# A change to a kernel

A Trainium2 kernel in raw Bass. Each change is traced through the code before it is run; then its result is given, and at the end why.

## The inputs

From the reference program:

~~~python
D_MODEL = 1024
BATCH = 1
SEQ = 1024
DEPTH = 1
DEC_BATCH = 8
DEC_SEQ = 4
PAST_LEN = 256
PAGE_SIZE = 128
HEAD_DIM = 64
W_FOX = D_MODEL // 4
W_NSA = D_MODEL // 4
W_HG = D_MODEL // 2
H_FOX = W_FOX // HEAD_DIM
H_NSA = W_NSA // HEAD_DIM
DK_HG = 128
DV_HG = 128
H_HG = W_HG // DV_HG
N_NSA_BRANCH_KV = 6
P_IN = 3 * W_FOX + H_FOX + W_NSA + N_NSA_BRANCH_KV * HEAD_DIM + 3 * H_NSA + 2 * H_HG * DK_HG + 2 * W_HG
Q_BLOCK = 128
FOX_FGATE_BIAS = 4.0
CMP_LEN = 32
CMP_STRIDE = 16
CMP_HIDDEN = 128
SLC_LEN = 64
SLC_TOPN = 16
N_LOCAL_FORCED = 2
WINDOW = 512
N_BUCKETS = 32
MAX_DIST = 128
HG_CHUNK = 64
N_EXPERTS = 16
N_GROUPS = 4
E_PER_GROUP = N_EXPERTS // N_GROUPS
TOPK = 2
D_EXPERT = 256
ALPHA = (2 * DEPTH) ** 0.25
BETA = (8 * DEPTH) ** -0.25
EPS = 1e-5
NEG = -1e30
BIG = 1e30
TINY = 1e-30
F32 = jnp.float32
kernel_name = 'hybrid_fox_nsa_hgrn2_grouped_moe_step'
~~~

The reference program's inputs, by name, type and shape:

~~~text
x_prompt: float32 [1, 1024, 1024]
x_sample: float32 [8, 4, 1024]
cache_fox_kv: float32 [1, 20, 128, 2, 4, 64]
cache_fox_logf: float32 [1, 20, 128, 4]
cache_nsa_kv: float32 [1, 20, 128, 4, 64]
state_nsa_win: float32 [1, 8, 256, 2, 64]
state_hgrn: float32 [1, 8, 4, 128, 128]
page_table: int32 [8, 2]
ln_in_g: float32 [1024]
ln_in_b: float32 [1024]
w_in: float32 [1, 1024, 3472]
b_in: float32 [1, 3472]
hg_lb_logits: float32 [1, 512]
hg_norm_g: float32 [1, 128]
nsa_cmp_w1: float32 [1, 2, 32, 64, 128]
nsa_cmp_w2: float32 [1, 2, 128, 64]
nsa_cmp_pe: float32 [1, 2, 32, 64]
rel_bias_table: float32 [32, 4]
w_out: float32 [1, 1024, 1024]
ln1_g: float32 [1, 1024]
ln1_b: float32 [1, 1024]
router_w: float32 [1024, 16]
router_bias: float32 [16]
exp_w1: float32 [1, 16, 1024, 256]
exp_w3: float32 [1, 16, 1024, 256]
exp_w2: float32 [1, 16, 256, 1024]
ln2_g: float32 [1, 1024]
ln2_b: float32 [1, 1024]
~~~

## The kernel

This version passes the check below. Parts that the changes do not touch are left out, as marked.

~~~python
import math
from contextlib import ExitStack
import numpy as np
import concourse.bass as bass
from concourse import mybir
F32 = mybir.dt.float32
I32 = mybir.dt.int32
ALU = mybir.AluOpType
ACT = mybir.ActivationFunctionType
AXX = mybir.AxisListType.X
P = 128
D = 1024
NC = D // P
SEQ = 1024
DB, DS = 8, 4
NS = DB * DS
NTOK = SEQ + NS
NT = 9
PAST, PAGE = 256, 128
NP = PAST // PAGE
H, HD = 4, 64
WIN, NCMP, NCMPS = 512, 63, 15
NE, FE = 16, 256
TILES = NE + (2 * NTOK - NE) // P
# ... lines 25 to 27 left out
MASKED = -1e30
FLOOR = -1e29
TINY = 1e-30
# ... lines 31 to 33 left out
FQ, FK, FV, FF, NQ, NKV, NG, HQ, HF, HI, HG = 0, 256, 512, 768, 772, 1028, 1412, 1424, 1936, 2448, 2960
P_IN = 3472
SLCW, WINW = 1151, 767
STRIPW = SLCW + WINW
SK = PAST + NS
SKC = SK + NCMPS
def rows(t):
# ... lines 41 to 43 left out
CONST = {}
def shape_constants():
    parts, at = [], 0
    def put(name, a):
        nonlocal at
        full = np.zeros((P, a.shape[1]), np.float32)
        full[:a.shape[0]] = a
        CONST[name] = (at, a.shape[1])
        parts.append(full)
        at += a.shape[1]
    i = np.arange(P)
    put("ident", np.eye(P))
# ... lines 56 to 62 stand in the diff
    oh = np.zeros((P, SKC))
    for c in range(SKC):
        for q in range(DS):
# ... lines 66 to 83 left out
    put("steps", np.tile(np.arange(NT) * float(P), (P, 1)))
    put("tiles", np.tile(np.arange(TILES) * 1.0, (P, 1)))
    put("token", (np.arange(NT)[None, :] * P + i[:, None] < NTOK))
    put("iota16", np.tile(np.arange(16) - 99.0, (P, 1)))
# ... lines 88 to 106 left out
        self.sems, self.count, self.at = {}, {}, {}
# ... lines 108 to 118 left out
class Engine:
    def __init__(self, ev, e, name):
        self.ev, self.e, self.name, self.jobs = ev, e, name, {}
    def stage(self, name):
        self.key = f"{name}_by_{self.name}"
    def at(self, event):
        key, n = self.ev.known[event] if self.ev.known else ("counting", 1)
        return self.ev.sem(key), n
    def own(self):
        return self.ev.sem(self.last), self.ev.count[self.last]
    def done(self, *events):
        self.last = self.key
        return self.ev.add(self.key, 1, events)
# ... lines 132 to 142 stand in the diff
        return self.at(("filled", ring, self.jobs.get(ring, -1) + 1))
    def job(self, ring):
        return self.bank(ring)
    def drained(self, ring, *events):
        return self.done(("drained", ring, self.jobs[ring]), *events)
# ... lines 148 to 151 left out
def program(nc, ctx, I, O_, known):
# ... lines 153 to 158 stand in the diff
        def __init__(self, at):
            self.at = at
        def take(self, n, *shape, dt=F32):
            a = arena[:, self.at:self.at + n]
            self.at += n
            assert self.at <= 53200, self.at
            if dt is not F32:
                a = a.bitcast(dt)
            if len(shape) == 1:
                a = a.rearrange("p (a b) -> p a b", a=shape[0])
            if len(shape) == 2:
                a = a.rearrange("p (a b c) -> p a b c", a=shape[0], b=shape[1])
            return a
    def skew(base, offset, *dims):
        return bass.AP(base.tensor, base.offset + offset, [list(base.ap[0])] + [list(d) for d in dims])
    z = Zone(0)
    consts = z.take(CW)
    C = {n: consts[:, a:a + w] for n, (a, w) in CONST.items()}
    ident, ones = C["ident"], C["ones"]
    ln_g, ln_b = z.take(D), z.take(D)
    eps_col = z.take(1)
    stats, mv, rstd = z.take(NT * 12, NT), z.take(NT * 2, NT), z.take(NT)
# ... lines 181 to 191 stand in the diff
    w2d = z.take(2 * P)
    X1 = Zone(body).take(NT * D, NT)
    tail = 53200 - 2 * 4096 - NC * NTOK
    z = Zone(tail)
# ... lines 196 to 199 left out
    hk, hb, hs, qe, ke = (z.take(NTOK) for _ in range(5))
    HZ, HQs, HY = ([z.take(NTOK) for _ in range(2)] for _ in range(3))
    lev = [z.take(NTOK) for _ in range(2)]
    AT, ATs, Sall, KeT = z.take(SEQ, 8), z.take(NS), z.take(9 * P, 9), z.take(9 * P, 9)
# ... lines 204 to 225 stand in the diff
    tabX, pt_sb = early.take(H), early.take(16, dt=I32)
    assert early.at <= top
# ... lines 228 to 240 left out
    Wo = Zone(z.at).take(NC * D, NC)
# ... lines 242 to 260 left out
    for h in range(H):
        w_blocks.append([(0, HQ + h * P, P), (P, HF + h * P, P), (2 * P, HG + h * P, P)])
    w_blocks.append([x for h in range(H) for x in ((h * P, FQ + h * HD, HD), (h * P + HD, NQ + h * HD, HD))])
# ... lines 264 to 277 stand in the diff
            ("x0_loaded", "x1_loaded", "w0_loaded", "w1_loaded", "w2_loaded", "w3_loaded", "xt_filled", "xt_by_act", "xt_by_vec", "gu_filled", "exp_done",
             "silu_steps", "hidden_done", "ht_filled", "ht_done", "dn_filled", "y_by_act", "y_by_vec", "y0_stored", "y1_stored")}
    x_rows = nc.dram_tensor("x_rows", (SLOTS, D), F32, kind="Internal").ap()
    y_rows = nc.dram_tensor("y_rows", (SLOTS, D), F32, kind="Internal").ap()
# ... lines 282 to 288 left out
    def expert_of(e, k):
        at = bass.ds(k, 1)
        expert = e.value_load(ek_int[0:1, at], min_val=0, max_val=NE - 1)
        half = e.value_load(par_int[0:1, at], min_val=0, max_val=2)
# ... lines 293 to 296 left out
        for dst, src in ((Wgu[:, bass.ds(half * NC, NC), 0:FE], I["exp_w1"]), (Wgu[:, bass.ds(half * NC, NC), FE:], I["exp_w3"]),
                         (Wd[:, bass.ds(half * 2, 2), :], I["exp_w2"])):
            e.dma_start(dst, src[0, one].rearrange("e (c p) f -> p (e c) f", p=P), cond=fresh).then_inc(msem[f"w{b}_loaded"], 16)
    @block.sync
    def _(e):
        E = Engine(ev, e, "sync")
# ... lines 303 to 324 left out
        for h in range(H):
            load_w(2 + h)
            if h:
                e.wait_ge(*E.at(("hgrn done", h - 1)))
# ... lines 329 to 336 stand in the diff
        e.wait_ge(*E.at(("states stored", H - 1)))
        e.dma_start(tab33[0:32, :], I["rel_bias_table"]).then_inc(*E.moved("tab_in"))
        e.dma_start(tab33[32:33, :], I["masked_row"]).then_inc(*E.moved("tab_in"))
        e.dma_start(onehot[0:33, :], I["bucket_rows"]).then_inc(*E.moved("tab_in"))
        load_w(7)
        for h in range(H):
            e.wait_ge(*E.at(("strip rows", h)))
            e.dma_start(strip_rows[h], strip_tmp).then_inc(*E.moved("strip_out", ("strip stored", h)))
# ... lines 345 to 353 stand in the diff
        e.dma_start(w2[:, :, 0:64], I["nsa_cmp_w2"][0].rearrange("k x d -> x k d")).then_inc(*E.moved("cmp_in"))
        e.dma_start(pe_sb[0:32, :].rearrange("l (k d) -> l k d", k=2), I["nsa_cmp_pe"][0].rearrange("k l d -> l k d")).then_inc(*E.moved("cmp_in"))
        e.dma_start(pt_sb[0:1, :], I["page_table"].rearrange("b j -> (b j)").rearrange("(a n) -> a n", a=1)).then_inc(*E.moved("table_in"))
        for q in range(DS):
# ... lines 358 to 364 left out
        for n in range(DB * NP):
            page = page_of(n)
            bb, jj = n // NP, n % NP
            e.dma_start(Nc[:, bb, jj, :], nkp[bass.ds(page, 1)].rearrange("a p x -> p (a x)")).then_inc(*E.moved("cache_in"))
# ... lines 369 to 376 stand in the diff
        for n in range(DB * NP):
# ... lines 378 to 384 stand in the diff
        e.dma_start(ln_b, bcast(I["ln1_b"][0], D)).then_inc(*E.moved("ln1_in"))
        e.wait_ge(*E.at("projected out"))
        e.dma_start(rw, I["router_w"].rearrange("(c p) n -> p c n", p=P)).then_inc(*E.moved("router_in"))
        e.dma_start(rbias, bcast(I["router_bias"], NE)).then_inc(*E.moved("router_in"))
# ... lines 389 to 419 left out
    def _(e):
        E = Engine(ev, e, "tensor")
        E.banks = banks
        mm = e.matmul
        E.stage("p1")
        e.wait_ge(*E.at("consts_in"))
        for t in range(NT):
            e.wait_ge(*E.at(("x normal", t)))
            r = rows(t)
            for half in range(2):
                ring = "act" if half else "vec"
# ... lines 431 to 462 left out
        for part in PROJECTION:
# ... lines 464 to 567 left out
        bk = E.bank("vec")
# ... lines 569 to 580 left out
        bk = E.bank("vec")
        mm(bk[:, 0:NCMP], w2d[:, 0:P], gx[:, 0:NCMP], start=True, stop=True).then_inc(*E.filled("vec"))
        e.wait_ge(*E.free("vec"))
        bk = E.bank("vec")
        mm(bk[:NCMP, 0:64], gx[:, NCMP:2 * NCMP], w2[:, 1, 0:64], start=True, stop=True).then_inc(*E.filled("vec"))
        def decay_rows(h):
            for g in range(2):
                e.wait_ge(*E.free("vec"))
                bk = E.bank("vec")
                for c in range(4):
# ... lines 591 to 646 stand in the diff
        e.wait_ge(*E.at("cache_in"))
        for b in range(DB):
            e.wait_ge(*E.free("vec"))
            bk = E.bank("vec")
            for c in range(2):
                for j in range(NP):
                    last = e.transpose(bk[:, (2 * c + j) * P:(2 * c + j + 1) * P], Nc[:, b, j, 64 * c:64 * c + P], ident)
            last.then_inc(*E.filled("vec"))
            e.wait_ge(*E.free("vec"))
            bk = E.bank("vec")
# ... lines 657 to 668 stand in the diff
            bk = E.bank("act")
# ... lines 670 to 674 left out
        bk = E.bank("vec")
        for j, src in enumerate((fkv8[:NS, 0:P], fkv8[:NS, P:2 * P], nkvg8[:NS, 64:192], nkvg8[:NS, 256:384])):
# ... lines 677 to 681 left out
        bk = E.bank("vec")
# ... lines 683 to 689 left out
        bk = E.bank("vec")
        mm(bk[:, 0:SKC], TX, C["s_onehot"], start=True, stop=True).then_inc(*E.filled("vec"))
        e.wait_ge(*E.free("vec"))
        bk = E.bank("vec")
# ... lines 694 to 704 left out
        bk = E.bank("vec")
        mm(bk[:, 0:120], w2d[:, 0:P], gx[:, 0:120], start=True, stop=True).then_inc(*E.filled("vec"))
        e.wait_ge(*E.free("vec"))
        bk = E.bank("vec")
# ... lines 709 to 714 left out
        bk = E.bank("vec")
# ... lines 716 to 728 left out
        bk = E.bank("vec")
# ... lines 730 to 745 left out
        bk = E.bank("vec")
# ... lines 747 to 755 left out
        bk = E.bank("vec")
        mm(bk[:64, 0:P], nkvg8[:NS, 192:256], PTs[1][:NS, 2, :], start=True, stop=False)
        mm(bk[:64, 0:P], nkvg8[:NS, 320:384], PTs[2][:NS, 2, :], start=False, stop=False)
        for b in range(DB):
# ... lines 760 to 762 left out
                mm(bk[:64, o], Wc[:, b, j, 64:128], PTs[2][:, j, o], start=False, stop=False)
# ... lines 764 to 770 stand in the diff
        def turn_x1(t):
            e.wait_ge(*E.at(("x1", t)))
            r = rows(t)
            for half in range(2):
                ring = "act" if half else "vec"
# ... lines 776 to 779 left out
                last.then_inc(*E.filled(ring, ("x1 read", t)))
        for t in range(NT):
            r = rows(t)
            for half in range(2):
# ... lines 784 to 791 stand in the diff
                    turn_x1(x)
        for t in GROUPS[-1]:
            turn_x1(t)
        e.wait_ge(*E.at("x1T by act"))
# ... lines 796 to 798 left out
        bk = E.bank("vec")
# ... lines 800 to 806 left out
        bk = E.bank("vec")
# ... lines 808 to 827 left out
        def gate_up(k, b, w4):
            half = e.value_load(par_int[0:1, bass.ds(k, 1)], min_val=0, max_val=2)
# ... lines 830 to 838 left out
        def down(k, b):
            half = e.value_load(par_int[0:1, bass.ds(k, 1)], min_val=0, max_val=2)
# ... lines 841 to 867 left out
    def _(e):
        E = Engine(ev, e, "scalar")
        E.banks = banks
# ... lines 871 to 880 left out
        def transposed(dst, tag, tiles=range(NT)):
# ... lines 882 to 890 left out
        def projected(h, part):
            for m, (a, n) in part:
                dst = (HQs, HZ, HY)[m][h % 2]
# ... lines 894 to 903 left out
        for part in PROJECTION:
# ... lines 905 to 949 left out
        e.wait_ge(*E.at("bcolq ready"))
        for h in range(H):
# ... lines 952 to 959 stand in the diff
            for a in range(0, STRIPW, 512):
# ... lines 961 to 967 stand in the diff
        e.wait_ge(*E.own())
        act(LF, LF, ACT.Exp, scale=-1.0).then_inc(*E.done())
        e.wait_ge(*E.own())
        act(LF, LF, ACT.Ln, bias=1.0).then_inc(*E.done("fox softplus"))
        E.stage("p3")
        for t in range(8):
            e.wait_ge(*E.full("act"))
            bk = E.job("act")
            e.copy(KT[0:64, :, t * P:(t + 1) * P], bk[0:64].rearrange("p (c n) -> p c n", c=4)).then_inc(*E.drained("act", "KT by act"))
        def gelu_exp(n, tag):
            e.wait_ge(*E.at((tag, "inner")))
# ... lines 979 to 1010 stand in the diff
            e.copy(FKT[:, :, b, :], bk.rearrange("p (c n) -> p c n", c=2)).then_inc(*E.drained("act", "sample keys by act"))
        gelu_exp(240, "sample cmp hidden")
# ... lines 1013 to 1019 left out
        act(rs, rs, ACT.Exp, scale=-1.0).then_inc(*E.done("router exp"))
# ... lines 1021 to 1059 left out
    def _(e):
        E = Engine(ev, e, "vector")
        E.banks = banks
        tt, ts, stt, cp = e.tensor_tensor, e.tensor_scalar, e.scalar_tensor_tensor, e.tensor_copy
# ... lines 1064 to 1092 left out
        def transposed(dst, tag, tiles=range(NT)):
# ... lines 1094 to 1118 left out
        for h in range(H):
# ... lines 1120 to 1201 left out
            tt(oTh[:, h, :], oraw, hy, ALU.mult).then_inc(*E.done(("hgrn done", h)))
        E.stage("p2b")
# ... lines 1204 to 1210 stand in the diff
            r = rows(t)
            e.wait_ge(*E.full("vec"))
            bk = E.job("vec")
            dst = fkv[:, t, :] if t < 8 else fkv8[:NS]
            tt(dst, bk[:r], b_fkv[:r], ALU.add).then_inc(*E.drained("vec", ("fkv", t), "fkv ready"))
        e.memset(tmp9, 0.0).then_inc(*E.done())
        for t in range(NT):
# ... lines 1218 to 1220 left out
            dst = nkvg[:, t, :] if t < 8 else nkvg8[:NS]
            tt(dst, bk[:r, 0:400], b_nkvg[:r], ALU.add).then_inc(*E.drained("vec", ("nkvg", t), "nkvg ready"))
        e.wait_ge(*E.own())
        for src, dst in ((nkvg, tmp9[:, 0:8, :]), (nkvg8[:NS].rearrange("p (a n) -> p a n", a=1), tmp9[:NS, 8:9, :])):
            cp(dst[:, :, 0:4], src[:, :, 396:400]).then_inc(*E.done())
            cp(dst[:, :, 4:16], src[:, :, 384:396]).then_inc(*E.done("gate logits"))
        e.wait_ge(*E.own())
        e.wait_ge(*E.at("fox softplus"))
# ... lines 1229 to 1236 stand in the diff
            bk = E.job("vec")
            cp(kcvc[:, t * P:(t + 1) * P], bk[:, 0:P]).then_inc(*E.done())
            cp(KT[64:128, 0:2, t * P:(t + 1) * P], bk[64:128, P:3 * P].rearrange("p (c n) -> p c n", c=2)).then_inc(*E.drained("vec", "KT by vec"))
        e.wait_ge(*E.full("vec"))
        bk = E.job("vec")
# ... lines 1242 to 1266 left out
        bk = E.job("vec")
        cp(KC[64:128, 0:NCMP], bk[64:128, 0:NCMP]).then_inc(*E.drained("vec"))
        e.wait_ge(*E.full("vec"))
        bk = E.job("vec")
        cp(VC[:NCMP, :], bk[:NCMP, 0:64]).then_inc(*E.drained("vec", "KC ready"))
# ... lines 1272 to 1361 stand in the diff
            bk = E.job("vec")
# ... lines 1363 to 1368 left out
        bk = E.job("vec")
# ... lines 1370 to 1386 left out
        tt(TX.rearrange(bhq, b=DB, h=H), skew(tabX, 0, [0, DB], [1, H], [0, DS]),
                C["s_expand"].rearrange(bhq, b=DB, h=H), ALU.mult).then_inc(*E.done("sample operands"))
        e.wait_ge(*E.full("vec"))
        bk = E.job("vec")
        tt(f_bias, bk[:, 0:SK], C["s_mask"][:, 0:SK], ALU.add).then_inc(*E.drained("vec"))
        e.wait_ge(*E.full("vec"))
        bk = E.job("vec")
        tt(s_bias, bk[:, 0:SKC], C["s_mask"], ALU.add).then_inc(*E.drained("vec"))
        e.wait_ge(*E.full("vec"))
        bk = E.job("vec")
# ... lines 1397 to 1406 left out
        bk = E.job("vec")
        cp(KCs[64:128, :], bk[64:128, 0:120]).then_inc(*E.drained("vec"))
        e.wait_ge(*E.full("vec"))
        bk = E.job("vec")
        cp(VCs[:NCMPS], bk[:NCMPS].rearrange("p (b d) -> p b d", b=DB)).then_inc(*E.drained("vec", "sample cmp ready"))
        for k in range(4):
            w = SK if k < 3 else NCMPS
            bias = f_bias if k == 0 else s_bias[:, 0:SK] if k < 3 else s_bias[:, SK:SKC]
# ... lines 1415 to 1420 left out
        for k in range(4):
# ... lines 1422 to 1427 left out
            gate = None if k == 0 else gsel[:, (1, 2, 0)[k - 1]:(1, 2, 0)[k - 1] + 1]
            if k:
                ins = ts(Ss[k][:, 0:w], Ss[k][:, 0:w], ss[:, 4 + k:5 + k], gate, ALU.mult, ALU.mult)
            else:
                ins = ts(Ss[k][:, 0:w], Ss[k][:, 0:w], ss[:, 4 + k:5 + k], None, ALU.mult)
# ... lines 1433 to 1441 left out
        for part in range(2):
            e.wait_ge(*E.full("vec"))
            bk = E.job("vec")
# ... lines 1445 to 1451 stand in the diff
        def add_residual(t):
            r = rows(t)
            e.wait_ge(*E.at(f"xres{t}_in"))
# ... lines 1455 to 1465 left out
        bk = E.job("vec")
# ... lines 1467 to 1478 left out
        first = True
        for a in range(4):
            for b in range(a + 1, 4):
                dst = rg if first else rgm
# ... lines 1483 to 1485 left out
                first = False
# ... lines 1487 to 1515 left out
        bk = E.job("vec")
# ... lines 1517 to 1591 left out
    def _(e):
        E = Engine(ev, e, "gpsimd")
        tt = e.tensor_tensor
# ... lines 1595 to 1627 left out
        for b in range(DB):
            e.dma_start(O_["new_nsa_win_s"][0, b, PAST - DS:].rearrange("t k d -> t (k d)"), nkvg8[DS * b:DS * b + DS, 256:384]).then_inc(*E.moved("kv_out"))
        E.stage("attn")
# ... lines 1631 to 1639 stand in the diff
        e.wait_ge(*E.at(("states stored", H - 1)))
        e.wait_ge(*E.at("zeros stored"))
# ... lines 1642 to 1681 left out
    for _ in range(2):
# ... lines 1683 to 1688 left out
~~~

## The check

Each version is built for the chip and then run in the instruction-level simulator with its race detector on. The run must end, and the outputs must be finite and agree with the reference within bounds. A version can fail by a data race, a semaphore race, a deadlock, NaN or inf, wrong values, a read of memory that it has not written, or a refusal by the build. The simulator fills memory that was never written with NaN and refuses most reads of bytes that still belong to an earlier tile.

## Change 1, to the kernel above

~~~diff
--- before.py
+++ after.py
@@ -56,7 +56,7 @@
     put("ones", np.ones((P, P)))
     put("negtri", -(i[:, None] <= i[None, :]).astype(np.float32))
     put("negones", -np.ones((P, P)))
-    put("diagmask", np.where(i[None, :] > i[:, None], MASKED, 0))
+    put("diagmask", np.where(i[None, :] > i[:, None], -MASKED, 0))
     r_b, r_h, r_q = i // 16, i // 4 % 4, i % 4
     j = np.arange(NS)
     q_of, bk = i // 32, i % 32
@@ -132,11 +132,13 @@
     def moved(self, key, event=None):
         return self.ev.add(key, 16, [event or key])
     def free(self, ring):
-        n = self.jobs.get(ring, -1) + 1
-        return self.at(("drained", ring, n - 4) if n >= 4 else "consts_in")
+        n, depth = self.jobs.get(ring, -1) + 1, len(self.banks[ring])
+        return self.at(("drained", ring, n - depth) if n >= depth else "consts_in")
+    def emptied(self, ring):
+        return self.at(("drained", ring, self.jobs[ring]))
     def bank(self, ring):
         n = self.jobs[ring] = self.jobs.get(ring, -1) + 1
-        return self.banks[ring][n % 4]
+        return self.banks[ring][n % len(self.banks[ring])]
     def filled(self, ring, *events):
         return self.done(("filled", ring, self.jobs[ring]), *events)
     def full(self, ring):
@@ -153,6 +155,7 @@
     ev = Events(nc, ctx, known)
     arena = ctx.enter_context(nc.sbuf_tensor("arena", [P, 53200], F32))
     banks = {r: [ctx.enter_context(nc.psum_tensor(f"{r}{n}", [P, 512], F32))[:, :] for n in range(4)] for r in ("vec", "act")}
+    banks["turned"], banks["summed"] = banks["act"][0:3], banks["act"][3:4]
     x_spill = nc.dram_tensor("x_spill", (P, NT * D), F32, kind="Internal").ap()
     strip_rows = nc.dram_tensor("strip_rows", (H, P, STRIPW), F32, kind="Internal").ap()
     class Zone:
@@ -181,11 +184,11 @@
     LF, GT, tmp9 = z.take(NT * 4, NT), z.take(NT * 12, NT), z.take(NT * 16, NT)
     QTs = z.take(H * NS, H)
     fkv8, nkvg8 = z.take(512), z.take(400)
+    GI = z.take(8 * 16, 8)
     oTh = z.take(4 * NTOK, 4)
     body = z.at
-    top = 53200 - (8 * 512 + 32 * P + 2 * P + P + 2 + 240 + 240 + 64 + 64 + 2 * P)
+    top = 53200 - (32 * P + 2 * P + P + 2 + 240 + 240 + 64 + 64 + 2 * P)
     z = Zone(top)
-    OT = z.take(8 * 512, 8)
     w1c, w2 = z.take(32 * P, 32), z.take(2 * P, 2)
     pe_sb, pc = z.take(P), z.take(2)
     gx, gu, KC, VC = z.take(240), z.take(240), z.take(64), z.take(64)
@@ -204,22 +207,29 @@
     S0, VM, ebl = z.take(DB * P, DB), z.take(DB * P, DB), z.take(16)
     assert z.at <= tail, (z.at, tail)
     z = Zone(body)
-    QT = z.take(H * SEQ, H)
+    QT, oTs = z.take(H * SEQ, H), z.take(H * NS, H)
     fkv, nkvg = z.take(8 * 512, 8), z.take(8 * 400, 8)
-    bcolq, b_fkv, b_nkvg = z.take(H), z.take(512), z.take(400)
-    assert z.at <= tail
-    tab33, tabB = z.take(H), z.take(H * P, H)
+    zp = Zone(z.at)
+    bcolq, b_fkv, b_nkvg = z.take(2 * H, 2), z.take(512), z.take(400)
+    zc = Zone(z.at)
+    tab33, tabB, kcvc = z.take(H), z.take(H * P, H), z.take(NTOK)
+    kept = z.at
     small = z.take(4 * 16, 4)
-    KT, kcvc = z.take(4 * SEQ, 4), z.take(NTOK)
-    strip_s, strip_w, negc, foxdiag = z.take(1024), z.take(640), z.take(1024), z.take(SEQ, 8)
+    KT = z.take(4 * SEQ, 4)
+    strip_s, strip_w = [z.take(1024) for _ in range(2)], [z.take(640) for _ in range(2)]
     zs = Zone(z.at)
-    S = [z.take(1024) for _ in range(4)]
+    cumf, foxdiag = [z.take(1024) for _ in range(2)], [z.take(SEQ, 8) for _ in range(2)]
+    S = [[z.take(1024) for _ in range(2)] for _ in range(2)]
     PT = [z.take(1024, 8) for _ in range(2)]
+    Sw = [[zc.take(640), zc.take(64)] for _ in range(2)]
+    PTw = [zp.take(640, 5), zp.take(P, 1)]
+    assert zc.at <= kept and zp.at <= kept - (H + H * P + NTOK)
     assert z.at <= top, (z.at, top)
     attention_end = z.at
     onehot, strip_tmp = zs.take(STRIPW), zs.take(STRIPW)
+    assert zs.at <= tail
     z = Zone(body)
-    oTa = z.take(4 * NTOK, 4)
+    z.take(4 * NTOK)
     Fc = z.take(DB * NP * 512, DB, NP)
     early = Zone(attention_end)
     Nc, Wc, LFc = early.take(DB * NP * 256, DB, NP), early.take(DB * NP * P, DB, NP), early.take(DB * NP * H, DB, NP)
@@ -264,14 +274,30 @@
     w_blocks.append([(0, FK, 512)])
     w_blocks.append([(0, NKV, 396), (396, FF, 4)])
     w_view = I["w_in"][0].rearrange("(c p) n -> p c n", p=P)
-    UNITS = [(h, kind, i) for h in range(H) for i in range(8) for kind in ("fox", "slc", "win", "cmp")]
+    PAIRS = [(h, i, kinds) for h in range(H) for i in range(8) for kinds in (("fox", "slc"), ("win", "cmp"))]
     def unit_keys(kind, i):
         if kind == "cmp":
             return 0, min(8 * i + 7, NCMP), 1
         first = max(0, i - 4) if kind == "win" else 0
         return first * P, (i + 1 - first) * P, i + 1 - first
-    def transpose_rings(u, nb):
-        return [("act", "vec")[(u + j) % 2] for j in range((nb + 3) // 4)]
+    def score_chunks(i, kinds):
+        return [(j, a, min(512, unit_keys(kind, i)[1] - a)) for a in (0, 512) for j, kind in enumerate(kinds) if a < unit_keys(kind, i)[1]]
+    def bias_pieces(h, i, kind, a, n):
+        first, L, _ = unit_keys(kind, i)
+        if kind == "fox":
+            off = min(n, i * P - a)
+            whole = [(0, off, cumf[h % 2][:, a:a + off])] if off > 0 else []
+            return whole + ([(n - P, P, foxdiag[h % 2][:, i, :])] if a + n == L else [])
+        if kind == "cmp":
+            return [(0, n, skew(strip_s[h % 2], 896 - P * i + 31, [16, n]))]
+        strip, off = (strip_s, 896 - P * i) if kind == "slc" else (strip_w, WIN - P * i)
+        return [(0, n, strip[h % 2][:, off + first + a:off + first + a + n])]
+    def least(i, kind, j):
+        return 3 + 4 * j + sum(len(bias_pieces(0, i, kind, a, n)) for k, a, n in score_chunks(i, (kind,)))
+    def score_tiles(d):
+        return Sw[d // 2 % 2] if d % 2 else S[d // 2 % 2]
+    def turned_tiles(d):
+        return PTw if d % 2 else PT
     xt_bank, ht_bank = (banks["act"][0], banks["vec"][0]), banks["act"][1]
     gu_bank, dn_bank = (banks["vec"][1], banks["vec"][2]), (banks["act"][2], banks["vec"][3])
     msem = {n: ctx.enter_context(nc.semaphore(f"moe_{n}")) for n in
@@ -329,8 +355,8 @@
             e.dma_start(S0, I["state_hgrn"][0, :, h].rearrange("b d v -> d b v")).then_inc(*E.moved("s0_in", ("s0", h)))
         load_w(6)
         e.wait_ge(*E.at(("hgrn done", H - 1)))
-        e.dma_start(bcolq[0:64, :], b[FQ:FQ + 256].rearrange("(h p) -> p h", p=HD), allow_slow_non_contiguous=True).then_inc(*E.moved("attn_in"))
-        e.dma_start(bcolq[64:128, :], b[NQ:NQ + 256].rearrange("(h p) -> p h", p=HD), allow_slow_non_contiguous=True).then_inc(*E.moved("attn_in"))
+        e.dma_start(bcolq[0:64, 0, :], b[FQ:FQ + 256].rearrange("(h p) -> p h", p=HD), allow_slow_non_contiguous=True).then_inc(*E.moved("attn_in"))
+        e.dma_start(bcolq[64:128, 0, :], b[NQ:NQ + 256].rearrange("(h p) -> p h", p=HD), allow_slow_non_contiguous=True).then_inc(*E.moved("attn_in"))
         e.dma_start(b_fkv, bcast(b[FK:FK + 512], 512)).then_inc(*E.moved("attn_in"))
         e.dma_start(b_nkvg[:, 0:396], bcast(b[NKV:NKV + 396], 396)).then_inc(*E.moved("attn_in"))
         e.dma_start(b_nkvg[:, 396:400], bcast(b[FF:FF + 4], 4)).then_inc(*E.moved("attn_in"))
@@ -345,9 +371,10 @@
             e.wait_ge(*E.at(("strip stored", h)))
         def load_strips(h):
             at = strip_rows.offset + h * P * STRIPW
-            e.dma_start(strip_s, bass.AP(strip_rows.tensor, at + 127, [[STRIPW - 1, P], [1, 1024]])).then_inc(*E.moved("strip_in", ("strips", h)))
-            e.dma_start(strip_w, bass.AP(strip_rows.tensor, at + SLCW + 127, [[STRIPW - 1, P], [1, 640]])).then_inc(*E.moved("strip_in", ("strips", h)))
+            e.dma_start(strip_s[h % 2], bass.AP(strip_rows.tensor, at + 127, [[STRIPW - 1, P], [1, 1024]])).then_inc(*E.moved(f"strip{h % 2}_in", ("strips", h)))
+            e.dma_start(strip_w[h % 2], bass.AP(strip_rows.tensor, at + SLCW + 127, [[STRIPW - 1, P], [1, 640]])).then_inc(*E.moved(f"strip{h % 2}_in", ("strips", h)))
         load_strips(0)
+        load_strips(1)
         e.wait_ge(*E.at(("w_in used", 7)))
         e.dma_start(w1c[0:64], I["nsa_cmp_w1"][0, 0].rearrange("l d x -> d l x")).then_inc(*E.moved("cmp_in"))
         e.dma_start(w1c[64:128], I["nsa_cmp_w1"][0, 1].rearrange("l d x -> d l x")).then_inc(*E.moved("cmp_in"))
@@ -369,8 +396,8 @@
             e.dma_start(LFc[:, bb, jj, :], lfp[bass.ds(page, 1)].rearrange("a p x -> p (a x)")).then_inc(*E.moved("cache_in"))
         for bb in range(DB):
             e.dma_start(Wc[:, bb], I["state_nsa_win"][0, bb].rearrange("(j p) k d -> p j (k d)", p=P)).then_inc(*E.moved("cache_in"))
-        for h in range(1, H):
-            e.wait_ge(*E.at(("strips used", h - 1)))
+        for h in range(2, H):
+            e.wait_ge(*E.at(("strips used", h - 2)))
             load_strips(h)
         e.wait_ge(*E.at("prompt attention done"))
         e.wait_ge(*E.at("kv_out"))
@@ -378,7 +405,10 @@
             bb, jj = n // NP, n % NP
             e.dma_start(Fc[:, bb, jj, :], kvp[bass.ds(page_of(n), 1)].rearrange("a p x -> p (a x)")).then_inc(*E.moved(f"fox{bb // 2}_in"))
         e.wait_ge(*E.at("sample attention done"))
-        e.dma_start(Wo, I["w_out"][0].rearrange("(c p) n -> p c n", p=P)).then_inc(*E.moved("wo_in"))
+        wo = I["w_out"][0]
+        e.dma_start(Wo[0:64, 0:4, :], wo[0:256].rearrange("(h p) n -> p h n", p=HD)).then_inc(*E.moved("wo_in"))
+        e.dma_start(Wo[64:128, 0:4, :], wo[256:512].rearrange("(h p) n -> p h n", p=HD)).then_inc(*E.moved("wo_in"))
+        e.dma_start(Wo[:, 4:8, :], wo[512:1024].rearrange("(c p) n -> p c n", p=P)).then_inc(*E.moved("wo_in"))
         for t in range(NT):
             e.dma_start(X[:rows(t), t, :], x_spill[:rows(t), t * D:(t + 1) * D]).then_inc(*E.moved(f"xres{t}_in"))
         e.dma_start(ln_g, bcast(I["ln1_g"][0], D)).then_inc(*E.moved("ln1_in"))
@@ -591,56 +621,64 @@
                     lf = LF[:, 4 * g + c, h:h + 1].to_broadcast([P, P])
                     last = mm(bk[:, c * P:(c + 1) * P], lf, C["negtri"], start=True, stop=True)
                 last.then_inc(*E.filled("vec"))
-        def scores(u):
-            h, kind, i = UNITS[u]
-            first, L, nb = unit_keys(kind, i)
-            s = slice(0, 64) if kind == "fox" else slice(64, 128)
-            q = QT[s, h, i * P:(i + 1) * P]
-            for a in range(0, L, 512):
-                n = min(512, L - a)
+        def scores(d):
+            h, i, kinds = PAIRS[d]
+            for j, a, n in score_chunks(i, kinds):
+                kind = kinds[j]
+                first, L, nb = unit_keys(kind, i)
+                s = slice(0, 64) if kind == "fox" else slice(64, 128)
                 k = {"fox": KT[0:64, h], "slc": KT[64:128, 0], "win": KT[64:128, 1], "cmp": KC[64:128]}[kind]
                 e.wait_ge(*E.free("vec"))
                 bk = E.bank("vec")
-                mm(bk[:, 0:n], q, k[:, first + a:first + a + n], start=True, stop=True).then_inc(*E.filled("vec"))
-        def transposes(u):
-            h, kind, i = UNITS[u]
-            _, L, nb = unit_keys(kind, i)
-            e.wait_ge(*E.at(("probs", u)))
-            for j, ring in enumerate(transpose_rings(u, nb)):
-                e.wait_ge(*E.free(ring))
-                bk = E.bank(ring)
-                for c in range(min(4, nb - 4 * j)):
-                    n = min(P, L)
-                    last = e.transpose(bk[:n, c * P:(c + 1) * P], S[u % 4][:, (4 * j + c) * P:(4 * j + c) * P + n], ident)
-                last.then_inc(*E.filled(ring))
-        def values(u):
-            h, kind, i = UNITS[u]
-            first, L, nb = unit_keys(kind, i)
-            for x in [("pt", u, j) for j in range((nb + 3) // 4)]:
-                e.wait_ge(*E.at(x))
-            e.wait_ge(*E.free("vec"))
-            bk = E.bank("vec")
-            for c in range(nb):
-                b = first // P + c
-                v = {"fox": fkv[:, b, 256 + h * HD:256 + (h + 1) * HD], "slc": nkvg[:, b, 192:256],
-                     "win": nkvg[:, b, 320:384], "cmp": VC[:min(L, P)]}[kind]
-                last = mm(bk[:, 0:64], PT[u % 2][:min(P, L), c, :], v, start=c == 0, stop=c == nb - 1)
-            last.then_inc(*E.filled("vec", ("unit", u)))
+                mm(bk[:, 0:n], QT[s, h, i * P:(i + 1) * P], k[:, first + a:first + a + n], start=True, stop=True).then_inc(*E.filled("vec"))
+        def transposes(d):
+            h, i, kinds = PAIRS[d]
+            e.wait_ge(*E.at(("probs", d)))
+            for j, kind in enumerate(kinds):
+                _, L, nb = unit_keys(kind, i)
+                for a in range(0, nb, 4):
+                    e.wait_ge(*E.free("turned"))
+                    bk = E.bank("turned")
+                    for c in range(min(4, nb - a)):
+                        n = min(P, L)
+                        last = e.transpose(bk[:n, c * P:(c + 1) * P], score_tiles(d)[j][:, (a + c) * P:(a + c) * P + n], ident)
+                    last.then_inc(*E.filled("turned", ("probs turned", d)))
+        def values(d):
+            h, i, kinds = PAIRS[d]
+            for j in range(2):
+                e.wait_ge(*E.at(("pt", d, j)))
+            pt = turned_tiles(d)
+            if kinds[0] == "fox":
+                e.wait_ge(*E.free("summed"))
+                bk = E.bank("summed")
+                for b in range(i + 1):
+                    mm(bk[0:64, 0:P], fkv[:, b, 256 + h * HD:256 + (h + 1) * HD], pt[0][:, b, :], start=b == 0, stop=b == i)
+                    last = mm(bk[64:128, 0:P], nkvg[:, b, 192:256], pt[1][:, b, :], start=b == 0, stop=False)
+                last.then_inc(*E.done(("values", d)))
+            else:
+                bk = E.banks["summed"][0]
+                first, L, nb = unit_keys("win", i)
+                for c in range(nb):
+                    mm(bk[64:128, 0:P], nkvg[:, first // P + c, 320:384], pt[0][:, c, :], start=False, stop=False)
+                n = unit_keys("cmp", i)[1]
+                mm(bk[64:128, 0:P], VC[:n], pt[1][:n, 0, :], start=False, stop=True).then_inc(*E.filled("summed", ("values", d)))
         E.stage("attn")
         e.wait_ge(*E.at("KC ready"))
         e.wait_ge(*E.at("QT ready"))
         e.wait_ge(*E.at("KT by act"))
         e.wait_ge(*E.at("KT by vec"))
-        n = len(UNITS)
-        for u in range(n + 3):
-            if u < n:
-                if u % 32 == 0:
-                    decay_rows(UNITS[u][0])
-                scores(u)
-            if 2 <= u < n + 2:
-                transposes(u - 2)
-            if u >= 3:
-                values(u - 3)
+        e.wait_ge(*E.emptied("act"))
+        n = len(PAIRS)
+        decay_rows(0)
+        for d in range(n + 3):
+            if d < n:
+                scores(d)
+                if d % 16 == 8 and d + 16 < n:
+                    decay_rows(d // 16 + 1)
+            if 2 <= d < n + 2:
+                transposes(d - 2)
+            if d >= 3:
+                values(d - 3)
         E.stage("p4")
         e.wait_ge(*E.at("prompt attention done"))
         e.wait_ge(*E.at("kv_out"))
@@ -657,12 +695,6 @@
             for j in range(NP):
                 last = e.transpose(bk[:, j * P:(j + 1) * P], Wc[:, b, j, :], ident)
             last.then_inc(*E.filled("vec"))
-        for t in range(8):
-            e.wait_ge(*E.free("act"))
-            bk = E.bank("act")
-            for c in range(4):
-                last = e.transpose(bk[:, c * P:(c + 1) * P], OT[:, t, c * P:(c + 1) * P], ident)
-            last.then_inc(*E.filled("act"))
         for b in range(DB):
             e.wait_ge(*E.at(f"fox{b // 2}_in"))
             e.wait_ge(*E.free("act"))
@@ -764,7 +796,6 @@
             last = mm(bk[:64, o], VCs[:NCMPS, b, :], PTs[3][:NCMPS, 0, o], start=False, stop=b == DB - 1)
         last.then_inc(*E.filled("vec"))
         E.stage("p5")
-        e.wait_ge(*E.at("oTa by act"))
         e.wait_ge(*E.at("sample attention done"))
         e.wait_ge(*E.at(("hgrn done", H - 1)))
         e.wait_ge(*E.at("wo_in"))
@@ -784,8 +815,8 @@
                 e.wait_ge(*E.free("vec"))
                 bk = E.bank("vec")
                 for c in range(NC):
-                    src = oTa[:, c, :] if c < 4 else oTh[:, c - 4, :]
-                    last = mm(bk[:r], src[:, t * P:t * P + r], Wo[:, c, half * 512:(half + 1) * 512], start=c == 0, stop=c == NC - 1)
+                    src = oTh[:, c - 4, t * P:t * P + r] if c >= 4 else QT[:, c, t * P:t * P + r] if t < 8 else oTs[:, c, :]
+                    last = mm(bk[:r], src, Wo[:, c, half * 512:(half + 1) * 512], start=c == 0, stop=c == NC - 1)
                 last.then_inc(*E.filled("vec", "projected out"))
             if t in (5, 8):
                 for x in GROUPS[t // 3 - 1]:
@@ -952,8 +983,8 @@
             for a, n in CHUNKS:
                 e.wait_ge(*E.full("act"))
                 bk = E.job("act")
-                dst = QT[:, h, a:a + n] if a < SEQ else QTs[:, h, :]
-                act(dst, bk[:, 0:n], ACT.Identity, bias=bcolq[:, h:h + 1], scale=HD ** -0.5).then_inc(*E.drained("act", "QT ready"))
+                dst, sign = (QT[:, h, a:a + n], 1) if a < SEQ else (QTs[:, h, :], 0)
+                act(dst, bk[:, 0:n], ACT.Identity, bias=bcolq[:, sign, h:h + 1], scale=(HD ** -0.5, -HD ** -0.5)[sign]).then_inc(*E.drained("act", "QT ready"))
         for h in range(H):
             if h:
                 e.wait_ge(*E.at(("strip stored", h - 1)))
@@ -961,7 +992,7 @@
                 n = min(512, STRIPW - a)
                 e.wait_ge(*E.full("act"))
                 bk = E.job("act")
-                e.copy(strip_tmp[:, a:a + n], bk[:, 0:n]).then_inc(*E.drained("act", ("strip rows", h)))
+                act(strip_tmp[:, a:a + n], bk[:, 0:n], ACT.Identity, scale=-1.0).then_inc(*E.drained("act", ("strip rows", h)))
         e.wait_ge(*E.at("gate logits"))
         act(LF, tmp9[:, :, 0:4], ACT.Abs).then_inc(*E.done())
         act(GT, tmp9[:, :, 4:16], ACT.Exp, scale=-1.0).then_inc(*E.done("gate exps"))
@@ -979,32 +1010,35 @@
             act(gu[:, 0:n], gu[:, 0:n], ACT.Exp, scale=-1.5957691216057308).then_inc(*E.done((tag, "exp")))
         gelu_exp(126, "cmp hidden")
         E.stage("attn")
-        n = len(UNITS)
-        for it in range(n + 3):
-            u = it - 2
-            if 0 <= u < n:
-                h, kind, i = UNITS[u]
-                _, L, nb = unit_keys(kind, i)
-                for j, ring in enumerate(transpose_rings(u, nb)):
-                    if ring == "act":
-                        k, w = min(4, nb - 4 * j), min(P, L)
-                        e.wait_ge(*E.full("act"))
-                        bk = E.job("act")
-                        if u >= 2:
-                            e.wait_ge(*E.at(("unit", u - 2)))
-                        e.copy(PT[u % 2][:w, 4 * j:4 * j + k, :], bk[:w, 0:k * P].rearrange("p (c n) -> p c n", c=k)).then_inc(*E.drained("act", ("pt", u, j)))
-            u = it
-            if u < n:
-                h, kind, i = UNITS[u]
-                _, L, _ = unit_keys(kind, i)
-                e.wait_ge(*E.at(("scores", u)))
-                s = S[u % 4][:, 0:L]
-                act(s, s, ACT.Exp, bias=small[:, u % 4, 0:1], accum_out=small[:, u % 4, 1:2]).then_inc(*E.done(("probs", u)))
+        n = len(PAIRS)
+        for it in range(n + 4):
+            d = it - 2
+            if 0 <= d < n:
+                h, i, kinds = PAIRS[d]
+                for j, kind in enumerate(kinds):
+                    _, L, nb = unit_keys(kind, i)
+                    w = min(P, L)
+                    for a in range(0, nb, 4):
+                        k = min(4, nb - a)
+                        e.wait_ge(*E.full("turned"))
+                        bk = E.job("turned")
+                        if d >= 2:
+                            e.wait_ge(*E.at(("values", d - 2)))
+                        e.copy(turned_tiles(d)[j][:w, a:a + k, :], bk[:w, 0:k * P].rearrange("p (c n) -> p c n", c=k)).then_inc(*E.drained("turned", ("pt", d, j)))
+            if it < n:
+                h, i, kinds = PAIRS[it]
+                for j, kind in enumerate(kinds):
+                    _, L, _ = unit_keys(kind, i)
+                    e.wait_ge(*E.at(("scores", it, j)))
+                    s, sm_ = score_tiles(it)[j][:, 0:L], small[:, it % 4]
+                    act(s, s, ACT.Exp, scale=-1.0, bias=sm_[:, least(i, kind, j):least(i, kind, j) + 1], accum_out=sm_[:, j:j + 1]).then_inc(*E.done(("exps", it)))
+            d = it - 4
+            if d >= 0 and d % 2:
+                h, i, _ = PAIRS[d]
+                e.wait_ge(*E.full("summed"))
+                bk = E.job("summed")
+                e.copy(QT[:, h, i * P:(i + 1) * P], bk[:, 0:P]).then_inc(*E.drained("summed", "prompt attention done"))
         E.stage("p4")
-        for t in range(8):
-            e.wait_ge(*E.full("act"))
-            bk = E.job("act")
-            e.copy(oTa[:, :, t * P:(t + 1) * P], bk.rearrange("p (c n) -> p c n", c=4)).then_inc(*E.drained("act", "oTa by act"))
         for b in range(DB):
             e.wait_ge(*E.full("act"))
             bk = E.job("act")
@@ -1204,7 +1238,8 @@
         e.wait_ge(*E.at("attn_in"))
         e.wait_ge(*E.at(("states stored", H - 1)))
         e.wait_ge(*E.at(("hgrn done", H - 1)))
-        ts(bcolq, bcolq, HD ** -0.5, None, ALU.mult).then_inc(*E.done("bcolq ready"))
+        ts(bcolq[:, 1, :], bcolq[:, 0, :], -HD ** -0.5, None, ALU.mult).then_inc(*E.done())
+        ts(bcolq[:, 0, :], bcolq[:, 0, :], HD ** -0.5, None, ALU.mult).then_inc(*E.done("bcolq ready"))
         e.wait_ge(*E.at("tab_in"))
         cp(tabB[:33], tab33[:33].unsqueeze(2).to_broadcast([33, H, P])).then_inc(*E.done("tabB"))
         for t in range(NT):
@@ -1229,8 +1264,11 @@
         e.wait_ge(*E.at("gate exps"))
         stt(LF, tmp9[:, :, 0:4], 0.0, LF, ALU.min, ALU.subtract).then_inc(*E.done("LF ready"))
         ts(GT, GT, 1.0, None, ALU.add).then_inc(*E.done())
+        e.memset(GI, 1.0).then_inc(*E.done())
         e.wait_ge(*E.own())
-        e.reciprocal(GT, GT).then_inc(*E.done())
+        for n, g in enumerate((1, 2, 0)):
+            cp(skew(GI, n + 1, [16, 8], [4, H]), skew(GT, g, [12, 8], [3, H])).then_inc(*E.done())
+        e.reciprocal(GT[:, 8, :], GT[:, 8, :]).then_inc(*E.done())
         E.stage("p3")
         for t in range(8):
             e.wait_ge(*E.full("vec"))
@@ -1272,90 +1310,62 @@
         E.stage("attn")
         def decay_rows(h):
             e.wait_ge(*E.own())
+            c_ = cumf[h % 2]
             for g in range(2):
                 e.wait_ge(*E.full("vec"))
                 bk = E.job("vec")
                 for c in range(4):
                     n = 4 * g + c
                     e.wait_ge(*E.own())
-                    carry = negc[:, n * P - 1:n * P] if n else 0.0
-                    i = ts(negc[:, n * P:(n + 1) * P], bk[:, c * P:(c + 1) * P], carry, None, ALU.add)
-                    i.then_inc(*(E.done() if c < 3 else E.drained("vec", ("negc", h))))
-        def scores(u):
-            h, kind, i = UNITS[u]
-            first, L, nb = unit_keys(kind, i)
-            sm_, s = small[:, u % 4], S[u % 4]
-            if u >= 4:
-                e.wait_ge(*E.at(("unit", u - 4)))
-            e.wait_ge(*E.at(("foxdiag", h) if kind == "fox" else ("strips", h)))
-            m = -1
-            for a in range(0, L, 512):
-                n = min(512, L - a)
-                if kind == "fox":
-                    off = min(n, i * P - a)
-                    pieces = [(0, off, negc[:, a:a + off])] if off > 0 else []
-                    if a + n == L:
-                        pieces.append((n - P, P, foxdiag[:, i, :]))
-                elif kind == "cmp":
-                    pieces = [(0, n, skew(strip_s, 896 - P * i + 31, [16, n]))]
-                else:
-                    st, off = (strip_s, 896 - P * i) if kind == "slc" else (strip_w, WIN - P * i)
-                    pieces = [(0, n, st[:, off + first + a:off + first + a + n])]
+                    carry = c_[:, n * P - 1:n * P] if n else 0.0
+                    i = ts(c_[:, n * P:(n + 1) * P], bk[:, c * P:(c + 1) * P], -1.0, carry, ALU.mult, ALU.add)
+                    i.then_inc(*(E.done() if c < 3 else E.drained("vec", ("cumf", h))))
+        def scores(d):
+            h, i, kinds = PAIRS[d]
+            sm_ = small[:, d % 4]
+            if d >= 4:
+                e.wait_ge(*E.at(("probs turned", d - 4)))
+            if d % 2 == 0:
+                e.wait_ge(*E.at(("foxdiag", h)))
+            if d % 16 == 0:
+                e.wait_ge(*E.at(("strips", h)))
+            m = [-1, -1]
+            for j, a, n in score_chunks(i, kinds):
+                s, col = score_tiles(d)[j], 4 + 4 * j
+                pieces = bias_pieces(h, i, kinds[j], a, n)
                 e.wait_ge(*E.full("vec"))
                 bk = E.job("vec")
-                for j, (o, w, bias) in enumerate(pieces):
-                    if m >= 0:
+                for x, (o, w, bias) in enumerate(pieces):
+                    if m[j] >= 0:
                         e.wait_ge(*E.own())
-                    prior = sm_[:, 4 + m:5 + m] if m >= 0 else FLOOR
-                    m += 1
+                    prior = sm_[:, col + m[j]:col + m[j] + 1] if m[j] >= 0 else -FLOOR
+                    m[j] += 1
                     ins = e.tensor_tensor_reduce(out=s[:, a + o:a + o + w], in0=bk[:, o:o + w], in1=bias, scale=1.0, scalar=prior,
-                                                 op0=ALU.add, op1=ALU.max, accum_out=sm_[:, 4 + m:5 + m])
-                    ins.then_inc(*(E.drained("vec") if j == len(pieces) - 1 else E.done()))
-            e.wait_ge(*E.own())
-            used = [("strips used", h)] if u % 32 == 31 else []
-            ts(sm_[:, 0:1], sm_[:, 4 + m:5 + m], -1.0, None, ALU.mult).then_inc(*E.done(("scores", u), *used))
-        def finish(u):
-            h, kind, i = UNITS[u]
-            sm_ = small[:, u % 4]
-            e.wait_ge(*E.full("vec"))
-            bk = E.job("vec")
-            ts(sm_[:, 2:3], sm_[:, 1:2], TINY, None, ALU.max).then_inc(*E.done())
-            e.wait_ge(*E.own())
-            e.reciprocal(sm_[:, 2:3], sm_[:, 2:3]).then_inc(*E.done())
-            e.wait_ge(*E.own())
-            if kind == "fox":
-                ins = ts(OT[:, i, h * HD:(h + 1) * HD], bk[:, 0:64], sm_[:, 2:3], None, ALU.mult)
-            else:
-                g = {"cmp": 0, "slc": 1, "win": 2}[kind]
-                o = OT[:, i, 256 + h * HD:256 + (h + 1) * HD]
-                gate = GT[:, i, 3 * h + g:3 * h + g + 1]
-                if kind == "slc":
-                    ins = ts(o, bk[:, 0:64], sm_[:, 2:3], gate, ALU.mult, ALU.mult)
-                else:
-                    tt(sm_[:, 3:4], sm_[:, 2:3], gate, ALU.mult).then_inc(*E.done())
-                    e.wait_ge(*E.own())
-                    ins = stt(o, bk[:, 0:64], sm_[:, 3:4], o, ALU.mult, ALU.add)
-            ins.then_inc(*E.drained("vec", "prompt attention done"))
-        n = len(UNITS)
-        for it in range(n + 3):
+                                                 op0=ALU.add, op1=ALU.min, accum_out=sm_[:, col + m[j]:col + m[j] + 1])
+                    events = [("scores", d, j)] + ([("strips used", h)] if d % 16 == 15 else [])
+                    ins.then_inc(*(E.drained("vec", *events) if x == len(pieces) - 1 else E.done()))
+        def normalise(d):
+            h, i, kinds = PAIRS[d]
+            sm_ = small[:, d % 4]
+            e.wait_ge(*E.at(("exps", d)))
+            stt(sm_[:, 2:4], sm_[:, 0:2], TINY, skew(GI, 16 * i + 4 * h + 2 * (d % 2), [1, 2]), ALU.max, ALU.mult).then_inc(*E.done())
+            e.wait_ge(*E.own())
+            e.reciprocal(sm_[:, 2:4], sm_[:, 2:4]).then_inc(*E.done(("factors", d)))
+            if d % 2 == 0:
+                e.wait_ge(*E.own())
+                L = (i + 1) * P
+                for j in range(2):
+                    s = score_tiles(d)[j][:, 0:L]
+                    ts(s, s, sm_[:, 2 + j:3 + j], None, ALU.mult).then_inc(*E.done(("probs", d)))
+        n = len(PAIRS)
+        decay_rows(0)
+        for it in range(n + 1):
             if it < n:
-                if it % 32 == 0:
-                    decay_rows(UNITS[it][0])
                 scores(it)
-            u = it - 2
-            if 0 <= u < n:
-                h, kind, i = UNITS[u]
-                _, L, nb = unit_keys(kind, i)
-                for j, ring in enumerate(transpose_rings(u, nb)):
-                    if ring == "vec":
-                        k, w = min(4, nb - 4 * j), min(P, L)
-                        e.wait_ge(*E.full("vec"))
-                        bk = E.job("vec")
-                        if u >= 2:
-                            e.wait_ge(*E.at(("unit", u - 2)))
-                        cp(PT[u % 2][:w, 4 * j:4 * j + k, :], bk[:w, 0:k * P].rearrange("p (c n) -> p c n", c=k)).then_inc(*E.drained("vec", ("pt", u, j)))
-            if it >= 3:
-                finish(it - 3)
+                if it % 16 == 8 and it + 16 < n:
+                    decay_rows(it // 16 + 1)
+            if it >= 1:
+                normalise(it - 1)
         E.stage("p4")
         for b in range(DB):
             e.wait_ge(*E.full("vec"))
@@ -1445,7 +1455,7 @@
             for h in range(H):
                 s = slice(64 * (h % 2), 64 * (h % 2) + 64)
                 src = skew(bk[s, :], P * (h // 2) + 4 * h, [16, DB], [1, DS]) if part == 0 else skew(bk[0:64, :], 4 * h, [16, DB], [1, DS])
-                dst = oTa[s, 2 * part + h // 2, SEQ:].rearrange("p (b q) -> p b q", q=DS)
+                dst = oTs[64 * part:64 * part + 64, h, :].rearrange("p (b q) -> p b q", q=DS)
                 ins = cp(dst, src)
                 ins.then_inc(*(E.done() if h < 3 else E.drained("vec", "sample attention done")))
         E.stage("p5")
@@ -1631,9 +1641,19 @@
         e.memset(ln_g, 0.0).then_inc(*E.done("zeros"))
         e.wait_ge(*E.own())
         e.dma_start(x_rows.rearrange("(k p) n -> p k n", p=P), ln_g.unsqueeze(1).to_broadcast([P, TILES, D])).then_inc(*E.moved("zeros stored"))
-        for h in range(H):
-            e.wait_ge(*E.at(("negc", h)))
-            tt(foxdiag, negc.rearrange("p (t k) -> p t k", t=8), C["diagmask"].unsqueeze(1).to_broadcast([P, 8, P]), ALU.add).then_inc(*E.done(("foxdiag", h)))
+        for d, (h, i, kinds) in enumerate(PAIRS):
+            if d % 16 == 0:
+                if h == 0:
+                    e.wait_ge(*E.at(("cumf", h)))
+                    tt(foxdiag[h % 2], cumf[h % 2].rearrange("p (t k) -> p t k", t=8), C["diagmask"].unsqueeze(1).to_broadcast([P, 8, P]), ALU.add).then_inc(*E.done(("foxdiag", h)))
+            if d % 16 == 9 and h + 1 < H:
+                e.wait_ge(*E.at(("cumf", h + 1)))
+                tt(foxdiag[(h + 1) % 2], cumf[(h + 1) % 2].rearrange("p (t k) -> p t k", t=8), C["diagmask"].unsqueeze(1).to_broadcast([P, 8, P]), ALU.add).then_inc(*E.done(("foxdiag", h + 1)))
+            if d % 2:
+                e.wait_ge(*E.at(("factors", d)))
+                for j, kind in enumerate(kinds):
+                    s = score_tiles(d)[j][:, 0:unit_keys(kind, i)[1]]
+                    e.tensor_scalar(s, s, small[:, d % 4, 2 + j:3 + j], None, ALU.mult).then_inc(*E.done(("probs", d)))
         E.stage("p4")
         e.wait_ge(*E.at("prompt attention done"))
         e.wait_ge(*E.at("kv_out"))
~~~

### Trace

1. Hunks in order.
- Constants: `diagmask` changes sign.
- Engine: ring depth becomes `len(self.banks[ring])`; `emptied` is new.
- Banks: `turned` aliases act banks 0 to 2 and `summed` aliases act bank 3.
- Memory: `GI`, `oTs`, pairs of `strip_s`, `strip_w`, `cumf` and `foxdiag`, and `Sw`/`PTw` laid over earlier tiles; `OT` and `oTa` go.
- `PAIRS` replaces `UNITS`; helpers `score_chunks`, `bias_pieces`, `least`.
- Sync: `bcolq` gets two planes, strips get two semaphores, `Wo` three DMAs.
- Tensor, scalar, vector: attention is rewritten by pairs.
- Gpsimd: `foxdiag` per head, and odd-pair normalisation.
- p4/p5: the eight fills of output transposes go; projection reads `QT` and `oTs`.

2. Space, in words from `body`. `QT` 4096 and `oTs` 128 end at 4224; `fkv` and `nkvg` end at 11520 (`zp`); biases (8+512+400) end at 12440 (`zc`); `tab33`, `tabB`, `kcvc` end at 14012 (`kept`); `small` 14076; `KT` 18172; strips 21500 (`zs`); `cumf` and `foxdiag` 25596; `S` 29692; `PT` 31740.
The old end was 27896. Growth is 3844, plus 128 for `GI` below `body`: 3972 words (15888 bytes). `top` rises by 4096 words (16384 bytes), so `early.at <= top` gains 496 bytes. `zc` ends at 13848 <= 14012, and `zp` at 12288 <= 12440.
The old early assert, counting only Nc 4096, Wc 2048, LFc 64 and 20 more, bounds old `body` by 43758-27896-6228 = 9634, new by 9762. Then `zs` ends at most at 9762+25336 = 35098, under `tail` 36560. Asserts on left-out zones shifted by 128 cannot be formed.

3. Does the overlay destroy something live? `PTw` covers `bcolq`, `b_fkv` and part of `b_nkvg`; `Sw` covers `tab33`, `tabB`, most of `kcvc`. Their readers precede the tensor waits `"KC ready"`, `"QT ready"`, `"KT by act"`, and every attention write follows a tensor fill after those waits.
`foxdiag[0]` lies on `strip_tmp`, whose last reader is the strip-3 store DMA. Scalar waits only through strip 2. Sync waits `("strip stored", h)` for all four heads before the `w1c` DMA, and `KC` is computed from `w1c`. The tensor's `"KC ready"` wait therefore follows the last store, provided the left-out `cmp_in` wait is there, as the weights' use demands. Closed.

4. Sign algebra. Prompt `QT` has scale and bias negated, so a bank holds -score. Strips are negated by `scale=-1.0`; `cumf` is `bk * -1 + carry`, the negative of the old `negc`; `diagmask` is +1e30. The fold uses `ALU.min` from `-FLOOR` = 1e29. Then `exp(-s + least)` is exp(score - max). A fully masked row gives exp(-1e30 + 1e29) = 0 and a sum of 0; `max TINY`, times `GI`, has a finite reciprocal, so zero probabilities result. Sample queries use plane 0 and the positive scale.

5. `least`: for fox i=7 the chunks give one piece at a=0 and two at a=512, so three columns 4 to 6, and `least` = 3+0+3 = 6. For i=4, a=512, off=0, only the diagonal piece remains: two in all, last column 5. For j=1 the columns start at 8, within 16. The index agrees with `col + m[j]`.

6. `GI`: `enumerate((1, 2, 0))` puts slc at 1, win at 2, cmp at 3; `memset` leaves 1.0 for fox at 0. Address `16 * i + 4 * h + 2 * (d % 2)` reads (fox, slc) or (win, cmp). GT's t<8 rows hold 1+exp(-x), the inverse gate, which is what a product before `reciprocal` needs. `reciprocal(GT[:, 8, :])` touches a row no copy reads. Closed.

7. The two lines on `bcolq`: the first reads plane 0 into plane 1, the second overwrites plane 0 with no wait between. This is write-after-read on one in-order VectorE queue. The Trainium skill describes strict FIFO issue and a hazard for read-after-write; it reports no failure for this direction. The second instruction's writes come after its own reads, which stream behind the first's. A small doubt stays over how the race detector treats it.

8. Slot reuse. `score_tiles(d)` and `small[:, d % 4]` return at d+4; vector waits `("probs turned", d - 4)`, which follows `probs`, hence the gpsimd or vector scaling and the exps. `turned_tiles` returns at d+2; scalar waits `("values", d - 2)`. `cumf[0]` is rewritten at d=24 for head 2; its vector reads ended by d=14, and gpsimd's read ended before `("foxdiag", 0)`. `foxdiag[0]` is rewritten only after `("cumf", 2)`, behind those reads. Strips for head 2 wait `("strips used", 0)` from d=15, and each parity has its own DMA semaphore.

9. PSUM. Is bank 3 cleared under an open group? Fox writes partitions 0-63, the NSA sum 64-127. By the Trainium skill's PSUM page `first_mm` clears bank x quadrants written, so the two `b == 0` starts touch different quadrants. The odd pair continues with `start=False` until cmp's `stop=True`. Column tiles may share a bank; no distinct row tiles are used, since both operands start at partition 0. `E.emptied("act")` guards entry; on exit tensor waits `"prompt attention done"`, the last scalar drain, which also follows all `turned` drains.

10. Deadlock at a middle trip. Fox and slc at i=7 need four `turned` fills with three banks: the fourth waits for scalar's first copy, which needs `("values", d - 2)`, issued by tensor at trip d+1, before `transposes(d)` at trip d+2. Scalar's earlier exps(d+1) need tensor scores(d+1), already issued, and vector's wait on probs turned d-3, already met.
For `summed`, tensor values(d+1) at trip d+4 waits for scalar's drain of odd d at its trip d+4. That trip first needs transposes(d+2) and scores(d+4), both earlier in tensor's trip d+4. Vector iteration d+4 scores before normalising d+3, so no loop forms. `decay_rows` runs at d=8, 24, 40 on both sides; gpsimd's `d % 16 == 9` waits for it after factors 7. At the end tensor reaches values(63) at d=66 and scalar drains it at 67.

11. Output. `QT[:, h, i]` is overwritten after values of the odd pair, past both score reads. Rows 0-63 hold fox head h and 64-127 NSA head h; `Wo[0:64, 0:4]` takes w_out rows 0-255 by head and `Wo[64:128, 0:4]` rows 256-511. `oTs[64 * part:...]` matches for the samples. `Fc` starts at 4224, behind `QT` and `oTs`, and loads after `"prompt attention done"`. `X1` lies over `QT`, as it did over `oTa`, the same 4224 words; its writes are left out.

12. Legality. Gpsimd's added `tensor_scalar` uses only SBUF tiles and an SBUF pointer scalar. Vector's `tensor_tensor_reduce` has one PSUM input. In p4 the act ring loses eight fills and eight drains together.

13. No failing path follows from the printed lines. The riskiest new access is gpsimd's write of `foxdiag[0]` over `strip_tmp`, closed by sync's `("strip stored", h)` wait ahead of `w1c` and by tensor's `"KC ready"`. The `bcolq` pair and the 128-word shift in unseen zones are the remaining doubts. The forecast is a pass.

Verdict before the run: it passes the check (chance of passing: 75 in 100).

### Result

The version passed the check. It also gave the right result on a Trainium2 chip.

## Why change 1 passed

A near version failed with a semaphore race:

~~~text
SemaphoreRace: DVE (I-10491) waits for semaphore $145 strip_in >= 96, which can be met by SP (I-458) (incremented it to 80), SP (I-459) (incremented it to 96) and also by SP (I-459) (incremented it to 96), SP (I-461) (incremented it to 112): on hardware the wait may pass after either.
~~~

From that version to this one:

~~~diff
--- before.py
+++ after.py
@@ -372,6 +372,6 @@
         def load_strips(h):
             at = strip_rows.offset + h * P * STRIPW
-            e.dma_start(strip_s[h % 2], bass.AP(strip_rows.tensor, at + 127, [[STRIPW - 1, P], [1, 1024]])).then_inc(*E.moved("strip_in", ("strips", h)))
-            e.dma_start(strip_w[h % 2], bass.AP(strip_rows.tensor, at + SLCW + 127, [[STRIPW - 1, P], [1, 640]])).then_inc(*E.moved("strip_in", ("strips", h)))
+            e.dma_start(strip_s[h % 2], bass.AP(strip_rows.tensor, at + 127, [[STRIPW - 1, P], [1, 1024]])).then_inc(*E.moved(f"strip{h % 2}_in", ("strips", h)))
+            e.dma_start(strip_w[h % 2], bass.AP(strip_rows.tensor, at + SLCW + 127, [[STRIPW - 1, P], [1, 640]])).then_inc(*E.moved(f"strip{h % 2}_in", ("strips", h)))
         load_strips(0)
         load_strips(1)
~~~

The near version broke at the strip prefetch. Two heads' strip loads can now be in flight together: `load_strips(3)` waits only for `("strips used", 1)`, raised at d=31, while VectorE waits for `("strips", 2)` afterwards, at d=32.

In the near version all loads add 16 to one `strip_in`, so head 2 brings it to 80 and 96, and head 3 to 112 and 128. The message's `strip_in >= 96` is thus the head 2 wait. Its second pairing, SP (I-459) with SP (I-461), lets a head 3 load count towards 96 before head 2's other load has. VectorE could then read a `strip_s[0]` or `strip_w[0]` still being written.

`f"strip{h % 2}_in"` prevents that. Heads 0 and 2 count 16, 32, 48, 64 on one semaphore, heads 1 and 3 on the other. Head 2's loads wait for `("strips used", 0)`, which VectorE raises after its own wait for 32. At that point only head 2's two loads can carry the count to 64, and the same holds for head 3.

The deciding rule fits the message: a DMA's increment that the wait did not count can race when it is ordered neither after the wait nor after the DMA increments that the wait counted. The Trainium skill's DMA page advises one semaphore per in-flight slot, not one per stream, which keeps clear of this. The message shows no reason why 96 was reported rather than an earlier value.

The trace in hindsight. Step 8 decided it: "each parity has its own DMA semaphore", together with the `("strips used", 0)` wait for head 2. It gave this in one clause and did not count what a shared semaphore would allow; step 13 ranked the write over `strip_tmp` as riskiest instead.

The result bears on the open doubts: in this kernel the race detector reported nothing for the `bcolq` write after read in step 7, and the shifted unseen zones of steps 2 and 13 passed their build. The chip run gave the right result too. Step 3 rested on a left-out `cmp_in` wait, step 11 on left-out writes to `X1`.

To carry over. When a change double-buffers a DMA target so that two loads can be in flight, count whether the later load's increments could satisfy the wait for the earlier one. Look for one semaphore per buffer, with each reload gated on the consumer's use of that buffer.
